# A change to a kernel

A Trainium2 kernel in raw Bass. Each change is traced through the code before it is run; then its result is given, and at the end why.

## The inputs

From the reference program:

~~~python
D_MODEL = 1024
BATCH = 1
SEQ = 256
DEPTH = 2
HEAD_DIM = 64
ROPE_THETA = 10000.0
EPS = 1e-6
Q_BLOCK = 128
A_HEADS = 4
MOBA_BLOCK = 256
MOBA_TOPK = 3
B_HEADS = 8
B_KV_HEADS = 2
WINDOW = 128
C_HEADS = 4
C_HALF = HEAD_DIM // 2
N_BRANCH = 3
D_FF = 2816
CONV_W = 3
A_W = A_HEADS * HEAD_DIM
B_QW = B_HEADS * HEAD_DIM
B_KVW = B_KV_HEADS * HEAD_DIM
C_W = C_HEADS * HEAD_DIM
IN_SIZES = (A_W, A_W, A_W, B_QW, B_KVW, B_KVW, C_W, C_W, C_W, N_BRANCH * D_MODEL)
IN_COLS = sum(IN_SIZES)
SPLIT_POINTS = tuple(np.cumsum(IN_SIZES)[:-1].tolist())
RWKV_HEADS = 8
RWKV_HEAD_DIM = 64
RWKV_WIDTH = RWKV_HEADS * RWKV_HEAD_DIM
DECAY_LORA = 64
AAA_LORA = 64
GATE_LORA = 128
RWKV_GN_EPS = 64e-5
RWKV_COLS = 3 * RWKV_WIDTH + DECAY_LORA + AAA_LORA + GATE_LORA
CONF_WIDTH = 256
CONF_CONV_WIDTH = 31
CONF_COLS = 2 * CONF_WIDTH
SHORT_WIDTH = 256
SHORT_CONV_WIDTH = 3
SHORT_COLS = 3 * SHORT_WIDTH
N_BRANCHES = 3
GATE_COLS = N_BRANCHES * D_MODEL
N_EXPERTS = 8
TOP_K = 2
def setup_inputs(seed=0):
    out = dict(first_inputs(seed))
    for name, value in second_inputs(seed + 1).items():
        if name != "x":
            out[name + "_2"] = value
    return out
def setup_inputs(seed=0):
    import zlib
    import numpy as np
    out = dict(_drawn_inputs(seed))
    spreads = {}
    factors = {'qn_a': 7.883,
     'kn_a': 8.0,
     'qn_b': 8.0,
     'kn_b': 8.0,
     'sinks': 7.046,
     'qn_c': 3.396,
     'kn_c': 3.256,
     'subln': 3.274,
     'conv_b': 4.725,
     'rwkv_w2_2': 8.0,
     'rwkv_a0_2': 5.546,
     'rwkv_k_k_2': 43.535,
     'rwkv_k_a_2': 7.489,
     'rwkv_ln_g_2': 30.483,
     'rwkv_ln_b_2': 29.517,
     'conf_dw_b_2': 5.206,
     'conf_ln_g_2': 21.696,
     'conf_ln_b_2': 23.408}
    for name, (base, spread) in spreads.items():
        noise = np.random.default_rng([zlib.crc32(name.encode()), seed]).standard_normal(out[name].shape)
        drawn = base * np.exp(spread * noise) if base else spread * noise
        out[name] = __import__('jax').numpy.asarray(drawn.astype(out[name].dtype))
    for name, factor in factors.items():
        out[name] = (out[name] * factor).astype(out[name].dtype)
    return out
~~~

## The kernel

This version passes the check below. Parts that the changes do not touch are left out, as marked.

~~~python
from contextlib import ExitStack
import numpy as np
import concourse.bass as bass
from concourse import mybir
F32 = mybir.dt.float32
F32R = mybir.dt.float32r
ALU = mybir.AluOpType
ACT = mybir.ActivationFunctionType
AX = mybir.AxisListType
P = 128
SEQ = 256
TB = SEQ // P
D = 1024
KT = D // P
DEPTH = 2
# ... lines 16 to 19 left out
UNIT = 2048
HD = 64
N_QK = 13
CHUNK = 64
KAPPA = float(np.exp(-0.5))
ALPHA = (2.0 * DEPTH) ** 0.25
RMS_EPS = 1e-6
# ... lines 27 to 36 left out
FFN = 3 * FJ
MIX2_0 = DEPTH * LAYER1
FFN_0 = MIX2_0 + MIX2
# ... lines 40 to 46 left out
SPLIT = 3
def ffn_order():
    order = []
# ... lines 50 to 55 left out
    order = []
# ... lines 57 to 66 left out
        self.at = [i % early if i < turnover else (i - turnover) % late for i in range(FFN)]
# ... lines 68 to 90 left out
        self.at, self.size = {}, 0
    def add(self, name, width):
        self.at[name] = (self.size, width)
# ... lines 94 to 117 left out
        self.now, self.steps, self.kind, self.start = 0, {}, "once", 0
    def done(self, *key):
        self.now += 1
        self.steps[key] = (self.kind, self.now - self.start)
        return self.sem, 1
    def _value(self, kind, n, lag=0):
# ... lines 124 to 129 left out
    def of(self, *key):
        return self.sem, self._value(*(self.steps.get(key) or self.known.get(key, ("once", 1))))
    def before(self, *key):
        return self.sem, self._value(*self.known.get(key, ("turn", 1)), lag=1)
    def last(self):
        return self.sem, self._value(self.kind, self.now - self.start)
    def same(self, key, as_key):
        self.steps[key] = self.steps[as_key]
    def enter(self):
        self.kind, self.start = "turn", self.now
# ... lines 140 to 144 left out
        self.kind, self.start = "after", self.now
        self.where["turn"] = self.where["turns"]
def emit(nc, known, stream, par_d, cst_d, rows_d, x_d, out_d, n_stages):
    ctx = ExitStack()
    with ctx:
        def sb(name, width):
            return ctx.enter_context(nc.sbuf_tensor(name, [P, -(-width // 8) * 8], F32))[:, 0:width]
# ... lines 152 to 168 left out
        Z = sb("Z", 21504)
        z_at = nc.sbuf_base - 4 * 21504
        def rounded(name, at, width, base=None):
            return nc.alloc_sbuf_tensor_at(name, [P, width], F32R, offset=(z_at if base is None else base) + 4 * at)[:, :]
        w_hi, w_lo = rounded("w_hi", 0, SPLIT * UNIT), rounded("w_lo", SPLIT * UNIT, SPLIT * UNIT)
        x_hi, x_lo = (rounded(n, a, KT * SEQ).rearrange("p (k n) -> p k n", k=KT)
                      for n, a in (("x_hi", 13440), ("x_lo", 15488)))
        h_hi, h_lo = (rounded(n, a, 1024).rearrange("p (b c n) -> p b c n", b=2, c=2)
                      for n, a in (("h_hi", 17536), ("h_lo", 18560)))
# ... lines 178 to 180 left out
        x1_hi, x1_lo = (rounded(n, a, KT * SEQ, base).rearrange("p (k n) -> p k n", k=KT)
                        for n, a, base in (("x1_hi", 0, xT_at), ("x1_lo", 10368, None)))
        mix_hi = rounded("mix_hi", 6144, SPLIT * UNIT)
        first_hi = rounded("first_hi", 0, UNIT)
        def in_half(n):
            return in_hi[:, (n % 2) * UNIT:(n % 2 + 1) * UNIT]
        def part(w, n):
            return w[:, (n % SPLIT) * UNIT:(n % SPLIT + 1) * UNIT]
        banks = [ctx.enter_context(nc.psum_tensor(f"bank{i}", [P, 512], F32))[:, :] for i in range(8)]
        def pr(name, i=0, n=1):
            a, _ = PAR.at[name]
            return par[:, a + i:a + i + n]
# ... lines 193 to 196 left out
        def sm(name, width):
            if name not in small_at:
                used = sum(w for _, w in small_at.values())
                assert used + width <= 512
                small_at[name] = (used, width)
            a, w = small_at[name]
            return small[:, a:a + w]
        T = steps("matmul_done")
        A = steps("scalar_done")
        V = steps("vector_done")
        G = steps("pool_done")
        s_head = ctx.enter_context(nc.semaphore("head_loaded"))
        s_const = ctx.enter_context(nc.semaphore("const_loaded"))
        s_par = ctx.enter_context(nc.semaphore("par_loaded"))
        s_x = [ctx.enter_context(nc.semaphore(f"x{tb}_loaded")) for tb in range(TB)]
# ... lines 212 to 219 left out
        def slot(u):
            return home(HOME[u])
        def slot_lo(u):
            return ring_lo[:, HOME[u] * UNIT:(HOME[u] + 1) * UNIT]
        def loaded(u):
            return s_slot[HOME[u]], 16 * HOME[:u + 1].count(HOME[u])
# ... lines 226 to 314 left out
        junk = Z[:, o + 5760 + 2 * D:o + 5760 + 3 * D]
        squares = Z[:, o + 5760 + 3 * D:o + 5760 + 3 * D + N_QK * SEQ]
        xr = xres.rearrange("p (b n) -> p b n", b=TB)
        xk = xT.rearrange("p (k n) -> p k n", k=KT)
        yk = yT.rearrange("p (k n) -> p k n", k=KT)
        gk = gates.rearrange("p (k n) -> p k n", k=24)
# ... lines 321 to 375 left out
        def _(sp):
# ... lines 377 to 431 left out
            for tb in range(TB):
                sp.wait_ge(*(V.of("x2", 1, tb) if n_stages == 4 else V.of("final")))
                sp.dma_start(out_rows[:, tb, :], xr[:, tb, :]).then_inc(s_out, 16)
            if n_stages >= 3:
                sp.wait_ge(*G.of("final"))
            sp.wait_ge(s_out, 32)
# ... lines 438 to 459 stand in the diff
                    for tb in range(TB):
# ... lines 461 to 463 left out
            def features(bank, w, c, ks):
                wv = w.rearrange("p (k n) -> p k n", k=KT)
# ... lines 466 to 469 left out
            def features_split(bank, w, x, halves=(0, 1)):
                for c in halves:
                    for k in range(KT):
                        at = slice(k * 256 + c * P, k * 256 + (c + 1) * P)
                        for a, b in ((0, 0), (0, 1), (1, 0)):
# ... lines 475 to 483 stand in the diff
                            r = mm(bank[:, tb * SEQ:(tb + 1) * SEQ], x[b][:, k, tb * P:(tb + 1) * P],
                                   w[a][:, k * 256:(k + 1) * 256], start=(k == 0 and a == b), stop=(k == KT - 1 and a == 1))
                return r
            def ffn_parts(n):
# ... lines 488 to 503 stand in the diff
                unit_of = [(0, 1, 2, 3), (2, 3, 0, 1)][blk == "b2"]
                here = set()
                late = BRANCHES[blk][-1][1]
                for n, (c, b) in enumerate(BRANCHES[blk]):
                    bank = banks[4 + n % 4]
# ... lines 509 to 514 left out
                    for half in range(2):
                        for k in range(k_at[b], k_at[b] + splits[b]):
# ... lines 517 to 520 left out
                            wv = slot(u).rearrange("p (c n) -> p c n", c=2)
# ... lines 522 to 524 left out
                    r.then_inc(*T.done("branch", blk, l, n))
                    for k in range(k_at[b], k_at[b] + splits[b]):
# ... lines 527 to 554 stand in the diff
                        return
                    if c == 0:
                        pe.wait_ge(*V.of("lo", u))
                        if n >= 3:
                            pe.wait_ge(*A.of("in1", l, n - 2))
                    product = tokens_split if n in (2, 8) else features_split
# ... lines 561 to 620 left out
                project(l, "b1", (2, 4, 2), u0 + N_IN1, lambda: pe.wait_ge(*V.of("cnormed", l)))
# ... lines 622 to 628 stand in the diff
                        continue
                    pe.wait_ge(*V.of("lo", u))
# ... lines 631 to 633 left out
                    else:
                        if j >= 2:
                            pe.wait_ge(*V.of("conv", kind, l, j - 2))
                        r = features_split(banks[4 + 2 * (j % 2) + (kind == "up")], *ffn_parts(n))
                    r.then_inc(*T.done("unit", u))
                    T.same((kind, l, j), ("unit", u))
# ... lines 640 to 646 stand in the diff
                if i >= 1:
                    pe.wait_ge(*V.of("rotsin", l, i - 1))
# ... lines 649 to 655 stand in the diff
                        continue
                    pe.wait_ge(*V.of("lo", u))
# ... lines 658 to 660 left out
                    else:
                        if j >= 2:
                            pe.wait_ge(*V.of("dense_hidden", j - 2))
                        r = features_split(banks[4 + 2 * (j % 2) + (kind == "up")], *ffn_parts(n))
                    r.then_inc(*T.done("unit", u))
                    T.same(("dense_" + kind, j), ("unit", u))
# ... lines 667 to 673 stand in the diff
                    return [(h, slice(64 * c, 64 * c + 64)) for h in hs for c in range(2)]
# ... lines 675 to 813 left out
                for tb in range(TB):
                    r = mm(banks[tb], pg[:, tb * P:(tb + 1) * P], pr(f"g2{l}", 0, 512), start=True, stop=True)
                r.then_inc(*T.done("outgate", l))
# ... lines 817 to 823 stand in the diff
                        pe.wait_ge(*loaded(u))
                        pe.wait_ge(*(V.of("shift", l, n - 4) if n - 4 < 7 else A.of("in2", l, n - 4)))
                    r = features(banks[4 + n % 4], slot(u), q // 2, range(4 * (q % 2), 4 * (q % 2) + 4))
                    if q == 3:
                        r.then_inc(*T.done("unit", u))
# ... lines 829 to 840 left out
                def conformer(step):
                    bank = banks[4 + fill.next_unit() % 4]
# ... lines 843 to 847 left out
                    src = (ctmp, conf)[step]
# ... lines 849 to 989 left out
        def _(sc):
            act_ = nc.scalar.activation
            def xT_out(tag, l, gain):
                for k in (0, 1, 4, 5):
                    sc.wait_ge(*T.of("turned", tag, l, 1, k | 1))
                    src = turn_bank(k)[:, (k % 2) * SEQ:(k % 2 + 1) * SEQ]
                    act_(xk[:, k, :], src, ACT.Copy, scale=pr(gain, k) if gain else 1.0)\
                        .then_inc(*A.done("xT", tag, l))
            def x_hi_out(tag, l, tb, gain, dst=x_hi, ks=range(KT)):
                for k in ks:
                    at = slice(tb * P, (tb + 1) * P)
                    if k % 2 == 0:
                        sc.wait_ge(*T.of("turned", tag, l, tb, k | 1))
                    src = turn_bank(k).rearrange("p (c n) -> p c n", c=2)[:, :, at]
                    if gain:
                        act_(dst[:, k, at], src[:, k % 2, :], ACT.Copy, scale=pr(gain, k)).then_inc(*A.done("x_hi", tag, l, tb, k))
                    elif k % 2:
                        act_(dst[:, k - 1:k + 1, at], src, ACT.Copy).then_inc(*A.done("x_hi", tag, l, tb, k))
# ... lines 1008 to 1015 left out
            def with_splits(tag, l, f0, evacuate):
                for n, step in enumerate(ffn_order()):
                    if n + 2 < FFN:
                        ffn_split(f0, n + 2)
                    if n == 0:
                        tokens_out(tag, l, f0)
                        continue
# ... lines 1023 to 1033 stand in the diff
                    if n < N_IN1:
                        sc.wait_ge(*loaded(u0 + n))
                        if n >= 3:
                            sc.wait_ge(*T.of("unit", u0 + n - 2))
                        act_(in_half(n) if n else first_hi, slot(u0 + n), ACT.Copy).then_inc(*A.done("hi", u0 + n))
# ... lines 1039 to 1054 stand in the diff
                    sc.wait_ge(*(T.of("unit", u) if n else T.of("first", "b1", l)))
                    if n == 0 and l:
                        sc.wait_ge(*V.of("merged", "b1", l - 1, 11))
# ... lines 1058 to 1072 left out
                for kind, n in SCHED:
# ... lines 1074 to 1087 left out
                    if kind == "vb":
                        sc.wait_ge(*T.of("vb", l))
                        act_(vtm[:, :, 256:384], banks[3][:, 0:SEQ].rearrange("p (b n) -> p b n", b=TB), ACT.Copy)\
                            .then_inc(*A.done("vb", l))
                    if kind not in ("score", "turn", "value"):
                        continue
# ... lines 1094 to 1099 stand in the diff
                                sc.wait_ge(*T.of("turnp", l, n - 3))
                            else:
# ... lines 1102 to 1115 left out
                    elif kind == "value" and br != "c0" and JOBS[n][3] == 64:
                        ot = JOBS[n][2]
                        sc.wait_ge(*T.of("value", l, n))
                        act_(yk[:, ot, :], banks[3][:, 0:SEQ], ACT.Copy).then_inc(*A.done("y", l, ot))
                unit(N_IN1 - 1)
                for i in range(2):
                    sc.wait_ge(*A.of("y", l, 6 + i))
                    act_(sq[:, 0, i * SEQ:(i + 1) * SEQ], yk[:, 6 + i, :], ACT.Square).then_inc(*A.done("csquare", l, i))
                sc.wait_ge(*T.of("csum", l))
# ... lines 1125 to 1134 stand in the diff
                        return
                    dst, c0 = (cg, 0) if kind == "gate" else (cv, 22)
# ... lines 1137 to 1159 left out
            def layer_norm_sum(tag, l, tb):
                sc.wait_ge(*V.of("negmean", tag, l, tb))
                sc.wait_ge(*A.last())
                act_(lnjunk, xr[:, tb, :], ACT.Square, bias=sm("negmean", 2)[:, tb:tb + 1],
# ... lines 1164 to 1171 stand in the diff
                def split(n):
                    sc.wait_ge(*loaded(u0 + n))
                    if n >= SPLIT:
                        sc.wait_ge(*T.of("unit", u0 + n - SPLIT))
                    act_(part(mix_hi, n), slot(u0 + n), ACT.Copy).then_inc(*A.done("hi", u0 + n))
# ... lines 1177 to 1186 left out
                def unit(n):
                    u = u0 + n
                    bank = banks[4 + n % 4] if n else banks[2]
# ... lines 1190 to 1365 left out
        def _(ve):
            v = nc.vector
            def own():
                ve.wait_ge(*V.last())
# ... lines 1370 to 1377 left out
            def x_lo_out(tag, l, tb, gain, hi=x_hi, lo=x_lo, ks=range(KT)):
                for k in ks:
                    at = slice(tb * P, (tb + 1) * P)
                    src = turn_bank(k).rearrange("p (c n) -> p c n", c=2)[:, :, at]
                    if k % 2 == 0:
                        ve.wait_ge(*A.of("x_hi", tag, l, tb, k | 1))
                    if gain:
                        v.scalar_tensor_tensor(out=lo[:, k, at], in0=src[:, k % 2, :], scalar=pr(gain, k),
                                               in1=hi[:, k, at].bitcast(F32), op0=ALU.mult, op1=ALU.subtract)\
                            .then_inc(*V.done("x_lo", tag, l, tb, k))
                    elif k % 2 == 0:
                        v.tensor_tensor(lo[:, k:k + 2, at], src, hi[:, k:k + 2, at].bitcast(F32), ALU.subtract)\
                            .then_inc(*V.done("x_lo", tag, l, tb, k))
                    else:
                        V.same(("x_lo", tag, l, tb, k), ("x_lo", tag, l, tb, k - 1))
# ... lines 1393 to 1404 left out
            def hidden_parts(h, j, key):
                own()
                if j >= 2:
                    ve.wait_ge(*T.of(*key[1]))
                v.tensor_copy(flat(h_hi[:, j % 2, :, :]), h).then_inc(*V.done("h_hi"))
# ... lines 1410 to 1448 stand in the diff
                    c, b = BRANCHES[blk][n]
                    into, g = (flat(gk[:, 8 * x + 2 * c:8 * x + 2 * c + 2, :]) for x in (first, b))
                    ve.wait_ge(*T.of("branch", blk, l, n))
# ... lines 1452 to 1461 left out
            def block1(l):
# ... lines 1463 to 1467 left out
                def split(n):
                    if n < N_IN1:
                        u = u0 + n
# ... lines 1471 to 1498 stand in the diff
                    b = i % 2
# ... lines 1500 to 1516 left out
                for kind, n in SCHED:
# ... lines 1518 to 1524 stand in the diff
                        continue
# ... lines 1526 to 1528 left out
                    if kind == "score":
# ... lines 1530 to 1535 left out
                        for i, s in enumerate((slice(0, 128), slice(128, 384))):
                            v.tensor_tensor_reduce(out=msk[:, n % 2, s], in0=banks[n % 2][:, s], in1=mask[:, s], scale=1.0,
                                                   scalar=-3.0e38, op0=ALU.add, op1=ALU.max,
                                                   accum_out=sm("rowmax", 2)[:, i:i + 1]).then_inc(*V.done("masked", l, n))
                        own()
                        if br == "b":
                            v.tensor_scalar(nm, sm("rowmax", 2), -scale, sm("negsink", 8)[:, h:h + 1], ALU.mult, ALU.min)\
                                .then_inc(*V.done("negmax", l, n))
# ... lines 1544 to 1549 stand in the diff
                            own()
                        v.reciprocal(rsm, rsm).then_inc(*V.done("rden", l, n))
                        own()
                        if br == "c1":
                            v.tensor_scalar(rsm, rsm, sm("neglam", 1), None, ALU.mult).then_inc(*V.done("rlam", l, n))
# ... lines 1555 to 1569 left out
                    v.scalar_tensor_tensor(out=yk[:, 6 + i, :], in0=yk[:, 6 + i, :], scalar=sm("sublnk", 1),
                                           in1=rs[:, 0, i * SEQ:(i + 1) * SEQ], op0=ALU.mult, op1=ALU.mult)\
                        .then_inc(*V.done("cnormed", l))
# ... lines 1573 to 1579 stand in the diff
                    dst, c0 = (cg, 0) if kind == "gate" else (cv, 22)
                    ve.wait_ge(*A.of("tap2", kind, l, j))
                    bank = ffn_bank(kind, j)
# ... lines 1583 to 1596 left out
            def swiglu():
# ... lines 1598 to 1604 left out
                with_splits(FFN_0, evacuate)
            def layer_norm(tag, l, out_key, ready, add, lo=None):
# ... lines 1607 to 1614 stand in the diff
                                    -1.0 / D, ALU.add, ALU.mult).then_inc(*V.done("negmean", tag, l, tb))
                def centre(tb):
                    if tb == 0:
                        ve.wait_ge(s_norm_rows, 16 * (2 * l + (2 if tag == "ln2" else 1)))
                    own()
                    v.scalar_tensor_tensor(out=lnx[:, tb, :], in0=xr[:, tb, :], scalar=negmean[:, tb:tb + 1],
                                           in1=norm_rows[:, 0:D], op0=ALU.add, op1=ALU.mult).then_inc(*V.done("lnx", tag, l, tb))
                def variance(tb):
                    ve.wait_ge(*A.of("lnsq", tag, l, tb))
                    v.tensor_scalar(ms[:, tb:tb + 1], sm("lnsq", 2)[:, tb:tb + 1], 1.0 / D, LN_EPS, ALU.mult, ALU.add)\
                        .then_inc(*V.done("lnvar", tag, l, tb))
                def scale(tb):
                    ve.wait_ge(*G.of("lnrstd", tag, l, tb))
                    ve.wait_ge(*V.of("lnx", tag, l, tb))
                    v.scalar_tensor_tensor(out=xr[:, tb, :], in0=lnx[:, tb, :], scalar=sm("rstd", 2)[:, tb:tb + 1],
                                           in1=norm_rows[:, D:2 * D], op0=ALU.mult, op1=ALU.add)\
                        .then_inc(*V.done(out_key, l, tb))
                add_and_sum(0)
                centre(0)
                variance(0)
                if tag == "ln1":
                    scale(0)
# ... lines 1637 to 1649 stand in the diff
                return v.scalar_tensor_tensor(out=d, in0=d, scalar=ALPHA, in1=banks[2 * tb + half], op0=ALU.mult, op1=ALU.add,
                                              accum_out=total)
            def mixer(l, u0):
# ... lines 1653 to 1658 left out
                def split(n):
                    u = u0 + n
                    ve.wait_ge(*A.of("hi", u))
                    v.tensor_tensor(slot_lo(u), slot(u), part(mix_hi, n).bitcast(F32), ALU.subtract).then_inc(*V.done("lo", u))
# ... lines 1663 to 1673 stand in the diff
                def shift(n):
                    ve.wait_ge(*A.of("unshift", l, n))
                    bank = banks[4 + n % 4] if n else banks[2]
# ... lines 1677 to 1703 left out
                v.tensor_tensor(flat(a_), flat(kk), flat(t2), ALU.mult).then_inc(*V.done("at", l))
# ... lines 1705 to 1805 left out
                for p in range(TB):
# ... lines 1807 to 1852 left out
                    for cc in range(2):
# ... lines 1854 to 1862 left out
                        src = stmp if c else banks[3]
# ... lines 1864 to 1877 left out
                merge("b2", l, range(4, 12))
# ... lines 1879 to 1885 stand in the diff
            for l in range(min(DEPTH, n_stages)):
# ... lines 1887 to 1890 left out
            if n_stages == 4:
# ... lines 1892 to 2052 left out
                own()
                def add_last(tb, half, total):
# ... lines 2055 to 2061 stand in the diff
            g = nc.gpsimd
            def own():
                po.wait_ge(*G.last())
# ... lines 2065 to 2067 left out
            def rms(tag, l):
# ... lines 2069 to 2162 left out
        half = dim // 2
# ... lines 2164 to 2177 left out
    same = i // CHUNK == j // CHUNK
# ... lines 2179 to 2212 left out
    at = [0]
# ... lines 2214 to 2218 left out
        for kind, j in ffn_order():
# ... lines 2220 to 2222 left out
        for kind, j in moe_order():
# ... lines 2224 to 2240 left out
        par[f"sinks{l}"] = np.tile(x["sinks"][l].reshape(1, 8), (P, 1))
        lam = np.concatenate([x[n][l] for n in ("lam_q1", "lam_k1", "lam_q2", "lam_k2")])
# ... lines 2243 to 2264 left out
    rows = np.stack([np.concatenate([x[n][l] for n in ("ln1_g_2", "ln1_b_2", "ln2_g_2", "ln2_b_2", "rwkv_ln_g_2",
                                                       "rwkv_ln_b_2")]) for l in range(DEPTH)])
# ... lines 2267 to 2282 left out
~~~

## The check

Each version is built for the chip and then run in the instruction-level simulator with its race detector on. The run must end, and the outputs must be finite and agree with the reference within bounds. A version can fail by a data race, a semaphore race, a deadlock, NaN or inf, wrong values, a read of memory that it has not written, or a refusal by the build. The simulator fills memory that was never written with NaN and refuses most reads of bytes that still belong to an earlier tile.

## Change 1, to the kernel above

~~~diff
--- before.py
+++ after.py
@@ -438,22 +438,31 @@
         @block.tensor
         def _(pe):
             mm = nc.tensor.matmul
-            def turn_block(src, tag, l, tb, ready):
+            def turn_block(src, tag, l, tb, ready, free=None):
                 pe.wait_ge(*ready)
                 for k in range(KT):
+                    if free and k % 2 == 0:
+                        pe.wait_ge(*free(k))
                     at = (k % 2) * SEQ + tb * P
                     t = nc.tensor.transpose(turn_bank(k)[:, at:at + P], src[:, tb, k * P:(k + 1) * P], ct("ident"))
                     if k % 2:
                         t.then_inc(*T.done("turned", tag, l, tb, k))
-            def first_unit(src, tag, l, ready, cleared, u, w, x):
-                for tb in range(TB):
-                    turn_block(src, tag, l, tb, ready[tb])
-                    if tb == 0:
-                        pe.wait_ge(*V.of("lo", u))
-                        if cleared:
-                            pe.wait_ge(*cleared)
-                    r = tokens_split(banks[3], w, x, (tb,), ready=lambda k: V.of("x_lo", tag, l, tb, k))
-                r.then_inc(*T.done("unit", u))
+            def first_unit(src, tag, l, ready, cleared, u, w, x, ahead):
+                def product(tb, ks):
+                    return tokens_split(banks[3], w, x, (tb,), ready=lambda k: V.of("x_lo", tag, l, tb, k), ks=ks)
+                turn_block(src, tag, l, 0, ready[0])
+                if ahead:
+                    pe.wait_ge(*V.of("lo", u))
+                    if cleared:
+                        pe.wait_ge(*cleared)
+                    product(0, range(ahead))
+                turn_block(src, tag, l, 1, ready[1], lambda k: V.of("x_lo", tag, l, 0, k | 1))
+                if not ahead:
+                    pe.wait_ge(*V.of("lo", u))
+                    if cleared:
+                        pe.wait_ge(*cleared)
+                product(0, range(ahead, KT))
+                product(1, range(KT)).then_inc(*T.done("unit", u))
             def turn_first(tag, l):
                 pe.wait_ge(*A.of("first_tokens", tag, l))
                 for c in range(2):
@@ -475,9 +484,10 @@
                             r = mm(bank[:, c * SEQ:(c + 1) * SEQ], w[a][:, at], x[b][:, k, :],
                                    start=(k == 0 and a == b), stop=(k == KT - 1 and a == 1))
                 return r
-            def tokens_split(bank, w, x, blocks=(0, 1), ready=None):
+            def tokens_split(bank, w, x, blocks=(0, 1), ready=None, ks=range(KT)):
+                r = None
                 for tb in blocks:
-                    for k in range(KT):
+                    for k in ks:
                         if ready:
                             pe.wait_ge(*ready(k))
                         for a, b in ((0, 0), (0, 1), (1, 0)):
@@ -488,16 +498,17 @@
                 return (part(w_hi, n), part(w_lo, n)), (x_hi, x_lo)
             def rows_split(j, n, key):
                 last = j == FJ - 1
-                order = [(c, tb) for tb in range(TB) for c in range(2)] if last else [(c, tb) for c in range(2) for tb in range(TB)]
-                for c, tb in order:
-                    for half in range(2):
-                        for a, b in ((h_hi, w_hi), (h_lo, w_hi), (h_hi, w_lo)):
-                            r = mm(banks[2 * tb + half], a[:, j % 2, c, tb * P:(tb + 1) * P],
-                                   part(b, n)[:, c * D + half * 512:c * D + (half + 1) * 512],
-                                   start=(j == 0 and c == 0 and a is h_hi and b is w_hi),
-                                   stop=(last and c == 1 and b is w_lo))
-                    if last and (c, tb) == (1, 0):
-                        r.then_inc(*T.done("rows", *key, 0))
+                order = [(c, tb, half) for c in range(2) for tb in range(TB) for half in range(2)]
+                if last:
+                    order = [(c, tb, half) for tb in range(TB) for half in range(2) for c in range(2)]
+                for c, tb, half in order:
+                    for a, b in ((h_hi, w_hi), (h_lo, w_hi), (h_hi, w_lo)):
+                        r = mm(banks[2 * tb + half], a[:, j % 2, c, tb * P:(tb + 1) * P],
+                               part(b, n)[:, c * D + half * 512:c * D + (half + 1) * 512],
+                               start=(j == 0 and c == 0 and a is h_hi and b is w_hi),
+                               stop=(last and c == 1 and b is w_lo))
+                    if last and c == 1 and (tb, half) != (1, 1):
+                        r.then_inc(*T.done("rows", *key, tb, half))
                 return r
             def project(l, blk, splits, u0, last_ready, bank_free=None):
                 k_at = [0, splits[0], splits[0] + splits[1]]
@@ -527,28 +538,28 @@
                         T.same(("unit", u0 + unit_of[k // 2]), ("branch", blk, l, n))
             def project_out(l, blk, u0):
                 at = 8 * BRANCHES[blk][0][1]
-                steps = [(n, c, tb) for n in range(2) for c in range(2) for tb in range(TB)]
-                steps += [(n, c, tb) for tb in range(TB) for n in (2, 3) for c in range(2)]
-                for n, c, tb in steps:
+                steps = [(n, c, tb, half) for n in range(2) for c in range(2) for tb in range(TB) for half in range(2)]
+                steps += [(n, c, tb, half) for tb in range(TB) for half in range(2) for n in (2, 3) for c in range(2)]
+                for n, c, tb, half in steps:
                     u = u0 + n
-                    if (c, tb) == (0, 0):
+                    if (c, tb, half) == (0, 0, 0):
                         pe.wait_ge(*loaded(u))
                         pe.wait_ge(*V.of("merged", blk, l, max(i for i, (m, b) in enumerate(BRANCHES[blk]) if m == n)))
                     wv = slot(u).rearrange("p (c n) -> p c n", c=2)
-                    for half in range(2):
-                        r = mm(banks[2 * tb + half], gk[:, at + 2 * n + c, tb * P:(tb + 1) * P],
-                               wv[:, c, half * 512:(half + 1) * 512], start=(n == 0 and c == 0), stop=(n == 3 and c == 1))
-                    if (n, c, tb) == (3, 1, 0):
-                        r.then_inc(*T.done("rows", blk, l, 0))
-                    elif (c, tb) == (1, 1):
+                    r = mm(banks[2 * tb + half], gk[:, at + 2 * n + c, tb * P:(tb + 1) * P],
+                           wv[:, c, half * 512:(half + 1) * 512], start=(n == 0 and c == 0), stop=(n == 3 and c == 1))
+                    if (c, tb, half) == (1, 1, 1):
                         r.then_inc(*T.done("unit", u))
-                T.same(("rows", blk, l, 1), ("unit", u))
+                    elif (n, c) == (3, 1):
+                        r.then_inc(*T.done("rows", blk, l, tb, half))
+                T.same(("rows", blk, l, 1, 1), ("unit", u))
             def block1(l):
                 u0 = l * LAYER1
                 if l == 0:
                     pe.wait_ge(s_head, 32)
                 first_unit(wides["b1"], "b1", l, [V.of("normed", "b1", l, tb) for tb in range(TB)],
-                           V.of("x_out", "f1", l - 1, 1) if l else None, u0, (first_hi, slot_lo(u0)), (x1_hi, x1_lo))
+                           V.of("x_out", "f1", l - 1, 1) if l else None, u0, (first_hi, slot_lo(u0)), (x1_hi, x1_lo),
+                           6 if l else 0)
                 def half(n, c):
                     u = u0 + n
                     if n == 0:
@@ -622,7 +633,7 @@
                 project_out(l, "b1", u0 + N_IN1 + N_PROJ)
                 f0 = u0 + N_IN1 + N_PROJ + N_OUT
                 first_unit(wides["f1"], "f1", l, [V.of("normed", "f1", l, tb) for tb in range(TB)], V.of("x_out", "b1", l, 1),
-                           f0, *ffn_parts(0))
+                           f0, *ffn_parts(0), 6)
                 for (kind, j), n in FFN_UNIT.items():
                     u = f0 + n
                     if n == 0:
@@ -640,7 +651,7 @@
                     if n == 1:
                         turn_first("f1", l)
                         T.same(("gate", l, 0), ("first", "f1", l))
-                T.same(("rows", "f1", l, 1), ("unit", u))
+                T.same(("rows", "f1", l, 1, 1), ("unit", u))
             def rotate(l, i):
                 c, m = QK_PAIRS[i]
                 pe.wait_ge(*V.of("qn", l, i))
@@ -649,7 +660,7 @@
                 mm(banks[7][:, 0:m * SEQ], ct("rot64" if c < 9 else "rot32"), qk[:, c * SEQ:(c + m) * SEQ],
                    start=True, stop=True).then_inc(*T.done("rotated", l, i))
             def swiglu():
-                first_unit(xr, "f2", 0, [V.of("x1", 0, tb) for tb in range(TB)], V.of("lnres", "ln1", 0, 1), FFN_0, *ffn_parts(0))
+                first_unit(xr, "f2", 0, [V.of("x1", 0, tb) for tb in range(TB)], V.of("lnres", "ln1", 0, 1), FFN_0, *ffn_parts(0), KT)
                 for (kind, j), n in FFN_UNIT.items():
                     u = FFN_0 + n
                     if n == 0:
@@ -667,7 +678,7 @@
                     if n == 1:
                         turn_first("f2", 0)
                         T.same(("dense_gate", 0), ("first", "f2", 0))
-                T.same(("rows", "f2", 0, 1), ("unit", u))
+                T.same(("rows", "f2", 0, 1, 1), ("unit", u))
             def rwkv(l, fill, conformer):
                 tc = nc.tensor
                 def heads_and_chunks(hs):
@@ -817,7 +828,7 @@
             def mixer(l, u0):
                 ready = [V.of("x_out", "f1", DEPTH - 1, tb) if l == 0 else V.of("x2", 0, tb) for tb in range(TB)]
                 first_unit(xr, "b2", l, ready, V.of("lnres", "ln2", 0, 1) if l else V.of("x_out", "f1", DEPTH - 1, 1), u0,
-                           (part(mix_hi, 0), slot_lo(u0)), (x_hi, x_lo))
+                           (part(mix_hi, 0), slot_lo(u0)), (x_hi, x_lo), 6 if l else 4)
                 def quarter(n, q):
                     u = u0 + n
                     if q == 0:
@@ -1023,11 +1034,13 @@
                     if n == 1:
                         evacuate("gate", 0)
                     evacuate(*step)
-            def rms_sum(tag, l, tb, ready):
+            def rms_sum(tag, l, tb, half, ready):
                 sc.wait_ge(*ready)
-                act_(junk, xr[:, tb, :], ACT.Square, accum_out=sm(f"ss{tag}", 2)[:, tb:tb + 1])\
-                    .then_inc(*A.done("ss", tag, l, tb))
-                sc.wait_ge(*A.last())
+                at = slice(half * 512, (half + 1) * 512)
+                act_(junk[:, at], xr[:, tb, at], ACT.Square, accum_out=sm(f"ss{tag}", 4)[:, 2 * tb + half:2 * tb + half + 1])\
+                    .then_inc(*A.done("ss", tag, l, tb, half))
+                if half:
+                    sc.wait_ge(*A.last())
             def block1(l):
                 u0 = l * LAYER1
                 def split(n):
@@ -1039,16 +1052,26 @@
                 if l:
                     sc.wait_ge(*T.of("unit", u0 - SPLIT))
                     split(0)
-                for tb in range(TB):
-                    rms_sum("b1", l, tb, V.of("x_out", "f1", l - 1, tb) if l else (s_x[tb], 16))
-                if l == 0:
-                    split(0)
+                    sc.wait_ge(*T.of("unit", u0 - 2))
+                    split(1)
+                    for tb, half in ((0, 0), (0, 1), (1, 0)):
+                        rms_sum("b1", l, tb, half, V.of("x_out", "f1", l - 1, tb, half))
+                    x_hi_out("b1", l, 0, f"attn_norm{l}", x1_hi, range(2))
+                    rms_sum("b1", l, 1, 1, V.of("x_out", "f1", l - 1, 1, 1))
+                    x_hi_out("b1", l, 0, f"attn_norm{l}", x1_hi, range(2, KT))
+                    x_hi_out("b1", l, 1, f"attn_norm{l}", x1_hi)
+                else:
+                    for tb in range(TB):
+                        for half in range(2):
+                            rms_sum("b1", l, tb, half, (s_x[tb], 16))
                     sc.wait_ge(s_head, 32)
-                for tb in range(TB):
-                    x_hi_out("b1", l, tb, f"attn_norm{l}", x1_hi)
-                split(1)
-                sc.wait_ge(*V.of("lamsum", l))
-                act_(sm("lamexp", 2), sm("lamsum", 2), ACT.Exp).then_inc(*A.done("lamexp", l))
+                    x_hi_out("b1", l, 0, f"attn_norm{l}", x1_hi)
+                    sc.wait_ge(*loaded(u0))
+                    for q in range(4):
+                        at = slice(q * 512, (q + 1) * 512)
+                        act_(first_hi[:, at], slot(u0)[:, at], ACT.Copy).then_inc(*A.done("hi", u0, q))
+                    x_hi_out("b1", l, 1, f"attn_norm{l}", x1_hi)
+                    split(1)
                 def unit(n):
                     u = u0 + n
                     bank = banks[4 + n % 2] if n else banks[2]
@@ -1094,6 +1117,9 @@
                     br = JOBS[n][0]
                     scale = 32 ** -0.5 if br[0] == "c" else HD ** -0.5
                     if kind == "score":
+                        if n == 0:
+                            sc.wait_ge(*V.of("lamsum", l))
+                            act_(sm("lamexp", 2), sm("lamsum", 2), ACT.Exp).then_inc(*A.done("lamexp", l))
                         sc.wait_ge(*V.of("negmax", l, n))
                         if n >= 3:
                             if JOBS[n - 3][0] != "c0":
@@ -1125,10 +1151,11 @@
                 act_(rs[:, 0, :], banks[0], ACT.Sqrt, bias=sm("rms_eps", 1), scale=1.0 / HD).then_inc(*A.done("crms", l))
                 for n in range(2):
                     ffn_split(u0 + N_IN1 + N_PROJ + N_OUT, n)
-                rms_sum("f1", l, 0, V.of("x_out", "b1", l, 0))
-                x_hi_out("f1", l, 0, f"mlp_norm{l}", ks=range(4))
-                rms_sum("f1", l, 1, V.of("x_out", "b1", l, 1))
-                x_hi_out("f1", l, 0, f"mlp_norm{l}", ks=range(4, KT))
+                for tb, half in ((0, 0), (0, 1), (1, 0)):
+                    rms_sum("f1", l, tb, half, V.of("x_out", "b1", l, tb, half))
+                x_hi_out("f1", l, 0, f"mlp_norm{l}", ks=range(2))
+                rms_sum("f1", l, 1, 1, V.of("x_out", "b1", l, 1, 1))
+                x_hi_out("f1", l, 0, f"mlp_norm{l}", ks=range(2, KT))
                 x_hi_out("f1", l, 1, f"mlp_norm{l}")
                 def evacuate(kind, j):
                     if kind == "down":
@@ -1164,8 +1191,11 @@
                      accum_out=sm("lnsq", 2)[:, tb:tb + 1]).then_inc(*A.done("lnsq", tag, l, tb))
             def layer_norm_and_hi(tag, l, to, to_l):
                 layer_norm_sum(tag, l, 0)
+                if tag == "ln2":
+                    layer_norm_sum(tag, l, 1)
                 x_hi_out(to, to_l, 0, None, ks=range(4))
-                layer_norm_sum(tag, l, 1)
+                if tag == "ln1":
+                    layer_norm_sum(tag, l, 1)
                 x_hi_out(to, to_l, 0, None, ks=range(4, KT))
                 x_hi_out(to, to_l, 1, None)
             def mixer(l, u0):
@@ -1410,39 +1440,48 @@
                 own()
                 v.tensor_tensor(flat(h_lo[:, j % 2, :, :]), h, flat(h_hi[:, j % 2, :, :]).bitcast(F32), ALU.subtract)\
                     .then_inc(*V.done(*key[0]))
+            def rms_mean_begun(tag, l, tb):
+                ve.wait_ge(*A.of("ss", tag, l, tb, 0))
+                v.tensor_scalar(sm("ms_begun", 2)[:, tb:tb + 1], sm(f"ss{tag}", 4)[:, 2 * tb:2 * tb + 1], 1.0 / D, RMS_EPS,
+                                ALU.mult, ALU.add).then_inc(*V.done("ms_begun", tag, l, tb))
             def rms_mean(tag, l, tb):
-                ve.wait_ge(*A.of("ss", tag, l, tb))
-                v.tensor_scalar(sm("ms", 2)[:, tb:tb + 1], sm(f"ss{tag}", 2)[:, tb:tb + 1], 1.0 / D, RMS_EPS, ALU.mult, ALU.add)\
-                    .then_inc(*V.done("rms", tag, l, tb))
+                ve.wait_ge(*A.of("ss", tag, l, tb, 1))
+                ve.wait_ge(*V.of("ms_begun", tag, l, tb))
+                v.tensor_scalar(sm("ms", 2)[:, tb:tb + 1], sm(f"ss{tag}", 4)[:, 2 * tb + 1:2 * tb + 2], 1.0 / D,
+                                sm("ms_begun", 2)[:, tb:tb + 1], ALU.mult, ALU.add).then_inc(*V.done("rms", tag, l, tb))
             def rms_apply(tag, l, tb):
                 ve.wait_ge(*G.of("rstd", tag, l, tb))
                 v.tensor_scalar(wides[tag][:, tb, :], xr[:, tb, :], sm("rstd", 2)[:, tb:tb + 1], None, ALU.mult)\
                     .then_inc(*V.done("normed", tag, l, tb))
-            def residual(tag, l, tb):
-                ve.wait_ge(*T.of("rows", tag, l, tb))
-                for half in range(2):
-                    d = xr[:, tb, half * 512:(half + 1) * 512]
-                    v.scalar_tensor_tensor(out=d, in0=banks[2 * tb + half], scalar=0.5 if tag == "b1" else 1.0, in1=d,
-                                           op0=ALU.mult, op1=ALU.add).then_inc(*V.done("x_out", tag, l, tb))
-            def rms_norm(tag, l, source, gain, hi, lo):
-                if source:
-                    residual(*source, 0)
+            def residual(tag, l, tb, half):
+                ve.wait_ge(*T.of("rows", tag, l, tb, half))
+                d = xr[:, tb, half * 512:(half + 1) * 512]
+                v.scalar_tensor_tensor(out=d, in0=banks[2 * tb + half], scalar=0.5 if tag == "b1" else 1.0, in1=d,
+                                       op0=ALU.mult, op1=ALU.add).then_inc(*V.done("x_out", tag, l, tb, half))
+                if half:
+                    V.same(("x_out", tag, l, tb), ("x_out", tag, l, tb, half))
+            def rms_norm(tag, l, source, gain, hi, lo, between):
+                residual(*source, 0, 0)
+                residual(*source, 0, 1)
+                rms_mean_begun(tag, l, 0)
+                between(0)
                 rms_mean(tag, l, 0)
                 if tag == "f1":
                     rms_apply(tag, l, 0)
-                if source:
-                    residual(*source, 1)
+                residual(*source, 1, 0)
                 if tag == "b1":
                     rms_apply(tag, l, 0)
-                    rms_mean(tag, l, 1)
-                x_lo_out(tag, l, 0, gain, hi, lo, range(4))
-                if tag == "f1":
-                    rms_mean(tag, l, 1)
-                    x_lo_out(tag, l, 0, gain, hi, lo, range(4, KT))
+                residual(*source, 1, 1)
+                rms_mean_begun(tag, l, 1)
+                x_lo_out(tag, l, 0, gain, hi, lo, range(2))
+                rms_mean(tag, l, 1)
+                x_lo_out(tag, l, 0, gain, hi, lo, range(2, 6))
                 rms_apply(tag, l, 1)
-                if tag == "b1":
-                    x_lo_out(tag, l, 0, gain, hi, lo, range(4, KT))
+                x_lo_out(tag, l, 0, gain, hi, lo, range(6, KT))
+                between(1)
                 x_lo_out(tag, l, 1, gain, hi, lo)
+                between(2)
+                between(3)
             def merge(blk, l, ns=range(12)):
                 first = BRANCHES[blk][0][1]
                 for n in ns:
@@ -1471,28 +1510,45 @@
                         ve.wait_ge(*A.of("hi", u))
                         hi = in_half(n) if n else first_hi
                         v.tensor_tensor(slot_lo(u), slot(u), hi.bitcast(F32), ALU.subtract).then_inc(*V.done("lo", u))
-                split(0)
-                rms_norm("b1", l, ("f1", l - 1) if l else None, f"attn_norm{l}", x1_hi, x1_lo)
-                if l == 0:
-                    ve.wait_ge(s_par, 16)
-                    ve.wait_ge(s_const, 16)
-                lam = pr(f"lam{l}", 0, 128)
-                for i in range(2):
-                    v.tensor_tensor(sm(f"lamprod{i}", 32), lam[:, 64 * i:64 * i + 32], lam[:, 64 * i + 32:64 * i + 64], ALU.mult)\
-                        .then_inc(*V.done("lamprod", l))
-                own()
-                for i in range(2):
-                    v.tensor_reduce(sm("lamsum", 2)[:, i:i + 1], sm(f"lamprod{i}", 32), AX.X, ALU.add)\
-                        .then_inc(*V.done("lamsum", l))
-                split(1)
+                def quarter(n, q, hi, ready):
+                    at = slice(q * 512, (q + 1) * 512)
+                    ve.wait_ge(*ready)
+                    v.tensor_tensor(slot_lo(u0 + n)[:, at], slot(u0 + n)[:, at], hi[:, at].bitcast(F32), ALU.subtract)\
+                        .then_inc(*V.done("lo", u0 + n))
+                if l:
+                    split(0)
+                    rms_norm("b1", l, ("f1", l - 1), f"attn_norm{l}", x1_hi, x1_lo,
+                             lambda q: quarter(1, q, in_half(1), A.of("hi", u0 + 1)))
+                else:
+                    rms_mean_begun("b1", l, 0)
+                    rms_mean("b1", l, 0)
+                    rms_apply("b1", l, 0)
+                    rms_mean_begun("b1", l, 1)
+                    rms_mean("b1", l, 1)
+                    rms_apply("b1", l, 1)
+                    x_lo_out("b1", l, 0, f"attn_norm{l}", x1_hi, x1_lo)
+                    for q in range(4):
+                        quarter(0, q, first_hi, A.of("hi", u0, q))
+                    x_lo_out("b1", l, 1, f"attn_norm{l}", x1_hi, x1_lo)
+                    split(1)
                 lam_init = 0.8 - 0.6 * float(np.exp(-0.3 * l))
-                ve.wait_ge(*A.of("lamexp", l))
-                v.scalar_tensor_tensor(out=sm("neglam", 1), in0=sm("lamexp", 2)[:, 1:2], scalar=-lam_init,
-                                       in1=sm("lamexp", 2)[:, 0:1], op0=ALU.add, op1=ALU.subtract)\
-                    .then_inc(*V.done("neglam", l))
-                v.tensor_scalar(sm("negsink", 8), pr(f"sinks{l}", 0, 8), -1.0, None, ALU.mult).then_inc(*V.done("negsink", l))
-                v.tensor_scalar(sm("sublnk", 1), pr(f"subln{l}", 0), 1.0 - lam_init, None, ALU.mult)\
-                    .then_inc(*V.done("sublnk", l))
+                def lambda_sums():
+                    lam = pr(f"lam{l}", 0, 128)
+                    for i in range(2):
+                        v.tensor_tensor(sm(f"lamprod{i}", 32), lam[:, 64 * i:64 * i + 32], lam[:, 64 * i + 32:64 * i + 64],
+                                        ALU.mult).then_inc(*V.done("lamprod", l))
+                    own()
+                    for i in range(2):
+                        v.tensor_reduce(sm("lamsum", 2)[:, i:i + 1], sm(f"lamprod{i}", 32), AX.X, ALU.add)\
+                            .then_inc(*V.done("lamsum", l))
+                    v.tensor_scalar(sm("negsink", 8), pr(f"sinks{l}", 0, 8), -1.0, None, ALU.mult).then_inc(*V.done("negsink", l))
+                    v.tensor_scalar(sm("sublnk", 1), pr(f"subln{l}", 0), 1.0 - lam_init, None, ALU.mult)\
+                        .then_inc(*V.done("sublnk", l))
+                def neg_lambda():
+                    ve.wait_ge(*A.of("lamexp", l))
+                    v.scalar_tensor_tensor(out=sm("neglam", 1), in0=sm("lamexp", 2)[:, 1:2], scalar=-lam_init,
+                                           in1=sm("lamexp", 2)[:, 0:1], op0=ALU.add, op1=ALU.subtract)\
+                        .then_inc(*V.done("neglam", l))
                 def qk_norm(i):
                     c, m = QK_PAIRS[i]
                     w, dim = m * SEQ, HD if c < 9 else 32
@@ -1518,7 +1574,12 @@
                     if kind == "half" and n % 2 == 0 and n:
                         split(n // 2 + 1)
                     if kind == "sumsq":
+                        if (l, n) == (0, 0):
+                            ve.wait_ge(s_par, 16)
+                            ve.wait_ge(s_const, 16)
                         qk_norm(n)
+                    if kind == "vb":
+                        lambda_sums()
                     if kind == "rotate":
                         qk_rot(n)
                     if kind not in ("score", "norm"):
@@ -1544,6 +1605,8 @@
                         else:
                             v.tensor_scalar(nm, sm("rowmax", 2), -scale, None, ALU.mult).then_inc(*V.done("negmax", l, n))
                     elif kind == "norm":
+                        if n == 0:
+                            neg_lambda()
                         ve.wait_ge(*A.of("exp", l, n))
                         if br == "b":
                             v.tensor_tensor(rsm, rsm, se, ALU.add).then_inc(*V.done("den", l, n))
@@ -1573,7 +1636,7 @@
                 merge("b1", l)
                 for n in range(2):
                     ffn_split(u0 + N_IN1 + N_PROJ + N_OUT, n)
-                rms_norm("f1", l, ("b1", l), f"mlp_norm{l}", x_hi, x_lo)
+                rms_norm("f1", l, ("b1", l), f"mlp_norm{l}", x_hi, x_lo, lambda i: None)
                 def evacuate(kind, j):
                     if kind == "down":
                         return
@@ -1607,8 +1670,8 @@
                 lnsum, negmean, ms = sm("lnsum", 4), sm("negmean", 2), sm("ms", 2)
                 lnx = lnxs[0] if tag == "ln1" else lnxs[1 + l]
                 def add_and_sum(tb):
-                    ve.wait_ge(*ready(tb))
                     for half in range(2):
+                        ve.wait_ge(*ready(tb, half))
                         add(tb, half, lnsum[:, 2 * tb + half:2 * tb + half + 1]).then_inc(*V.done("lnres", tag, l, tb))
                     own()
                     v.tensor_scalar(negmean[:, tb:tb + 1], lnsum[:, 2 * tb:2 * tb + 1], lnsum[:, 2 * tb + 1:2 * tb + 2],
@@ -1637,13 +1700,22 @@
                 add_and_sum(1)
                 if tag == "ln2":
                     scale(0)
-                if lo:
-                    lo(0, range(4))
-                variance(1)
-                centre(1)
+                if tag == "ln2":
+                    variance(1)
+                    centre(1)
+                    if lo:
+                        lo(0, range(6))
+                else:
+                    if lo:
+                        lo(0, range(4))
+                    centre(1)
+                    variance(1)
+                    if lo:
+                        lo(0, range(4, KT))
                 scale(1)
                 if lo:
-                    lo(0, range(4, KT))
+                    if tag == "ln2":
+                        lo(0, range(6, KT))
                     lo(1, range(KT))
             def add_rows(tb, half, total):
                 d = xr[:, tb, half * 512:(half + 1) * 512]
@@ -1663,11 +1735,12 @@
                 split(0)
                 if l == 0:
                     for tb in range(TB):
-                        residual("f1", DEPTH - 1, tb)
+                        for half in range(2):
+                            residual("f1", DEPTH - 1, tb, half)
                     for tb in range(TB):
                         x_lo_out("b2", l, tb, None)
                 else:
-                    layer_norm("ln2", 0, "x2", lambda tb: T.of("rows", "f2", 0, tb), add_rows,
+                    layer_norm("ln2", 0, "x2", lambda tb, half: T.of("rows", "f2", 0, tb, half), add_rows,
                                lambda tb, ks: x_lo_out("b2", l, tb, None, ks=ks))
                 split(1)
                 xT_out("b2", l, None)
@@ -1879,7 +1952,7 @@
                 if l == 0:
                     for n in range(2):
                         ffn_split(FFN_0, n)
-                layer_norm("ln1", l, "x1", lambda tb: T.of("rows", "b2", l, tb), add_rows,
+                layer_norm("ln1", l, "x1", lambda tb, half: T.of("rows", "b2", l, tb, half), add_rows,
                            None if l else lambda tb, ks: x_lo_out("f2", 0, tb, None, ks=ks))
                 if l:
                     xT_out("f2", l, None)
@@ -2055,7 +2128,7 @@
                     d = xr[:, tb, half * 512:(half + 1) * 512]
                     return v.scalar_tensor_tensor(out=d, in0=banks[2 + 4 * tb + half], scalar=1.0, in1=d, op0=ALU.mult,
                                                   op1=ALU.add, accum_out=total)
-                layer_norm("ln2", 1, "x2", lambda tb: T.of("last_scattered", tb), add_last)
+                layer_norm("ln2", 1, "x2", lambda tb, half: T.of("last_scattered", tb), add_last)
             V.steps[("final",)] = (V.kind, V.now - V.start)
         @block.gpsimd
         def _(po):
~~~

### Trace

**Step 1. Inventory.**
- PE `turn_block` gains `free`. `first_unit` gains `ahead` and splits its first block into k ranges (turn banks, `banks[3]`).
- `tokens_split` gains `ks`.
- `rows_split` and `project_out` reorder banks 0 to 3, with `rows` keys per (tb, half).
- Callers pass `ahead`: b1 0 or 6, f1 6, f2 KT, b2 4 or 6.
- Scalar: half-width `rms_sum`, `ss` of width 4, early `split(1)`, quartered `hi` at l=0, `lamexp` moved to score 0.
- Scalar `layer_norm_and_hi` is reordered for ln2.
- Vector: `ms_begun`, half residuals, `between` quarters, `lambda_sums` at `vb`, `neg_lambda` at norm 0, s_par and s_const waits moved to sumsq 0.
- `layer_norm` readiness is per half, with a new order of `centre`, `variance` and `lo`.

**Step 2. Turn banks.** Does transposing block 1 now hit a bank still being read? Block tb writes columns `(k % 2) * SEQ + tb * P`, so both blocks share a bank per k pair. With ahead=6, PE has waited only for `x_lo` k=0..5 before block 1. For k=0,2,4,6, `free(k)` waits on `x_lo` tb 0 of 1,3,5,7. `x_lo_out` itself waits on `x_hi` k|1 before its read, so both readers precede the write. Without a gain, `V.same` gives odd keys the even value, which covers both columns. The bank is guarded.

**Step 3. Accumulation in banks[3].** `product(0, range(6))` starts at k=0. `product(0, range(6, KT))` has no start and stops at k=7. Only then does product(1) start at column 256. The PSUM page says a start clears the whole bank's bits; tb 0 is already finished, so no sum is lost. With ahead=KT the second product is an empty range, and `r = None` is returned and unused. With ahead=0, the first call is skipped and the full range runs later. The `.then_inc` call acts on product(1), which is never empty.

**Step 4. Row orders.** In `rows_split` at the last j, each (tb, half) runs c=0 then c=1, and c=1 completes the bank. Keys go to (0,0), (0,1), (1,0); (1,1) is aliased to the unit. Start belongs to j=0, c=0, so the last pass does not start. `project_out` starts at n=0, c=0 for each bank, and steps for n=2,3 finish one bank at a time. At (3,1), three banks get `rows` and (1,1,1) gets `unit`. For n=0..2 the unit increment falls at (1,1,1), the last step of that n while n<2. For n=2 it falls at tb=1, half=1, c=1, also its last. Vector reads a bank only after its own key, and PE then writes others. Block tags `b1`, `f1`, `f2`, `b2` all receive the (1,1) alias.

**Step 5. Norm at b1, l=1, as a cycle question.** Scalar: split 0, split 1, sums (0,0), (0,1), (1,0), x_hi k=0,1, sum (1,1), x_hi k=2..7. Vector: residuals (0,0), (0,1), begun 0, quarter 0, mean 0, residual (1,0), apply 0, residual (1,1), begun 1, x_lo 0..1, mean 1, x_lo 2..5, apply 1, x_lo 6..7, quarter 1, x_lo tb 1, then quarters 2 and 3. PE turns block 0 after apply 0. x_lo 0,1 needs x_hi 0,1, which Scalar issues before it waits for `x_out` (1,1), already issued. Mean 1 needs sum (1,1), whose wait is met. PE products 0..5 need x_lo 0..5, all before apply 1. Free(6) needs x_lo 7, after apply 1 but not after block 1. PE needs `lo` of u0 only. No cycle. f1 has the same shape with apply 0 earlier.

**Step 6. Junk and sums.** Is there an unordered write after write? Sums (0,0) and (1,0) share a `junk` half; `sc.wait_ge(*A.last())` after (0,1) orders them. (1,0) and (1,1) use different halves. The columns `2 * tb + half` are four distinct ones. `ms_begun` holds ss0/D + eps and `rms_mean` adds ss1/D, so the mean is right. Its scalar2 is an fp32 [P,1] SBUF operand, which the Vector page allows, and a wait on `ms_begun` precedes the read. The new small columns fall under an assert of 512; most widths are not printed.

**Step 7. Early buffers at l=1.** f1 units u0-3, u0-2, u0-1 use parts 0, 1, 2, since 66 is a multiple of 3. `split(0)` waits on u0-3; `split(1)` waits on u0-2, which fits `in_half(1)` on part 1 if `in_hi` begins at 0, an unprinted base. x1_lo, at 10368..12416, overlaps part 2 of w_lo at 10240..12288. Its first write follows residual (1,1), which waits on unit u0-1. Closed. Apply 0 now precedes the end of bank (1,1), so `wides["b1"]` must not overlay part 2 or h. Its place is left out, as is that of `ring_lo` for the early quarter.

**Step 8. l=0.** `first_hi` is written in quarters with keys ("hi", u0, q), and Vector waits on each key. `lo` of u0 takes the last quarter's value, and PE waits on that. No printed line asks `A.of("hi", u0)` at l=0, because Vector's `split(0)` is skipped. Scalar's block 1 x_hi needs turned block 1, which needs only normed 1 and x_lo block 0; both are issued before any wait on the quarters. Gains follow s_head through Scalar.

**Step 9. Constant waits moved.** s_par and s_const used to precede `lo` of unit 1, giving PE and Scalar an indirect order. Now Vector waits at sumsq 0. Does PE read a late constant in its sumsq product earlier? That product and the split of constants between the head and const loads are left out. `rotate` waits on `qn`, after the new waits, so it is covered. The rest remains the main doubt.

**Step 10. Lambda.** Scalar at score 0 waits on `lamsum`; Vector produces it at `vb`. `neg_lambda` at norm 0 waits on `lamexp`. This is acyclic if `vb` precedes score 0 in SCHED, which is not printed. Within Vector, `own()` orders lamprod before lamsum, `own()` after masking orders `negsink`, and `own()` before `rlam` orders `neglam`.

**Step 11. Layer norms.** ln2: Scalar sums 0 and 1, then x_hi. Vector reaches negmean 1 before scale 0, and variance 1 waits on lnsq 1, which needs only negmean 1. Then lo 0..5, scale 1, lo 6..7: PE's ahead=6 agrees, as block 1 waits on scale 1. ln1: lo 0..3, centre 1, variance 1, lo 4..7, scale 1; ahead=KT needs all eight, all before scale 1. lnsq 1 comes after x_hi 0..3 on Scalar, and those need only turned block 0. Each scale writes xr after its lnsq, through variance and lnrstd. `add` waits per half. `last_scattered` ignores half.

**Step 12. Weighing.** No printed line yields a fault. The riskiest new access is the block 1 transpose into a bank still being read, closed by `pe.wait_ge(*free(k))`. What could overturn this is a race on constants in PE, or on `wides["b1"]`, in unprinted parts. The forecast is a pass.

Verdict before the run: it passes the check (chance of passing: 75 in 100).

### Result

The version passed the check.

## Why change 1 passed

A near version failed with a data race:

~~~text
PsumBankConflict: PSUM bank conflict (core 0): PE WRITE(bank0) and the earlier Activation READ(bank0) both use PSUM bank 0, partitions 0-31, and nothing orders them: the earlier instruction is Activation instruction #6 and engine PE is only synchronized with Activation instructions through #4.
Prior Instruction I-13367 : ACT Activation out=[dt.float32r@x1_hi_59_set+256:[[2048, 128], [1, 128]]] in=[dt.float32@bank0_set+256:[[512, 128], [1, 128]], 0, dt.float32@par_set+1:[[3016, 128], [1, 1]], 0] func=ActivationFunctionType.Copy  update:S[scalar_done]++1
[cut]
~~~

From that version to this one (the hunks that bear on the fault; 6 others are left out):

~~~diff
--- before.py
+++ after.py
@@ -439,7 +439,9 @@
         def _(pe):
             mm = nc.tensor.matmul
-            def turn_block(src, tag, l, tb, ready):
+            def turn_block(src, tag, l, tb, ready, free=None):
                 pe.wait_ge(*ready)
                 for k in range(KT):
+                    if free and k % 2 == 0:
+                        pe.wait_ge(*free(k))
                     at = (k % 2) * SEQ + tb * P
                     t = nc.tensor.transpose(turn_bank(k)[:, at:at + P], src[:, tb, k * P:(k + 1) * P], ct("ident"))
@@ -455,5 +457,5 @@
                         pe.wait_ge(*cleared)
                     product(0, range(ahead))
-                turn_block(src, tag, l, 1, ready[1])
+                turn_block(src, tag, l, 1, ready[1], lambda k: V.of("x_lo", tag, l, 0, k | 1))
                 if not ahead:
                     pe.wait_ge(*V.of("lo", u))
~~~

The easiest place to break is the block 1 transpose. It writes `turn_bank(k)` at `(k % 2) * SEQ + tb * P`, in the bank from which Scalar (`x_hi_out`) and Vector (`x_lo_out`) still read block 0. Before the change, `first_unit` ran block 0's product first, and its per-k `x_lo` waits held PE back. Except where `ahead` is `KT`, the new form moves some or all of those waits after the second `turn_block`: at layer 0 `b1`, `ahead` is 0, so none stands before it.

`pe.wait_ge(*free(k))`, with `V.of("x_lo", tag, l, 0, k | 1)`, restores the order. Vector's `x_lo` itself follows `A.of("x_hi", ..., k | 1)`, so one wait covers both readers of the pair.

The near version lacks it. Its message names a PE write to bank 0 against Activation #6, the copy to `x1_hi` from `bank0_set+256` with gain `par_set+1`, which fits k=1, block 0. PE was ordered only through #4. Four layer 0 sums, then copies k=0 and k=1, likely make #5 and #6.

The rule comes from the message, and the PSUM page agrees: accesses by two engines to one bank and quadrant need ordering. That page says an actual overlap raises `PSUM_COLLISION` on the chip; not run there.

The trace in hindsight. The forecast was right. Step 2 decided it: it asked whether the block 1 transpose meets readers of block 0, and closed that with `free(k)` plus Vector's wait on `x_hi`. The near version fails at just that place. One number in step 7 is wrong: a gate or up unit holds 256 of the 2816 `D_FF` columns, so `FJ` is 11 and `FFN = 3 * FJ` is 33, not 66. As 33 is also a multiple of 3, the parts named there stand. Step 2 worked with `ahead` 6; the message likely concerns `ahead` 0, where the same wait serves. Steps 7, 9 and 10 rested on left-out lines: the bases of `in_hi`, `wides["b1"]` and `ring_lo`, the loading of constants, and the order in `SCHED`. The pass settles those doubts for the simulator only.

To carry over. When a product whose per-k waits also guarded a shared PSUM bank is moved after the next transpose into that bank, check that the transpose itself now waits for every engine that reads the bank, including the case where nothing runs ahead.
